# Conformer stage: how the depthwise taps on VectorE are spread around the gating steps, and where the last weight split sits

A Trainium2 kernel in Tile, reviewed for correctness before it was run.

## The reference

~~~python
import jax, jax.numpy as jnp
from jax import lax
import numpy as np
D_MODEL = 1024
BATCH = 1
SEQ = 512
DEPTH = 2
N_RET_HEADS = 4
RET_HEAD_DIM = 128
RET_WIDTH = N_RET_HEADS * RET_HEAD_DIM
POOL_WINDOWS = (2, 4, 8, 16)
POOL_GROUP_DIM = 128
POOL_WIDTH = len(POOL_WINDOWS) * POOL_GROUP_DIM
MIX_WIDTH = RET_WIDTH + POOL_WIDTH
IN_WIDTH = 4 * RET_WIDTH + POOL_WIDTH
CHUNK = 128
ROPE_BASE = 10000.0
CONV_WIDTH = 31
D_FF = -(-8 * D_MODEL // (3 * 256)) * 256
EPS = 1e-6
N_EVEN = (DEPTH + 1) // 2
N_ODD = DEPTH // 2
kernel_name = "retention_pool_conformer_hybrid"
def rms_norm(x, g):
    x32 = x.astype(jnp.float32)
    y = x32 * lax.rsqrt(jnp.mean(x32 * x32, axis=-1, keepdims=True) + EPS)
    return (y * g).astype(x.dtype)
def rope(t, positions):
    half = t.shape[-1] // 2
    inv_freq = ROPE_BASE ** (-jnp.arange(half, dtype=jnp.float32) / half)
    ang = positions.astype(jnp.float32)[..., None] * inv_freq
    cos = jnp.cos(ang)[:, :, None, :]
    sin = jnp.sin(ang)[:, :, None, :]
    t1, t2 = t[..., :half], t[..., half:]
    return jnp.concatenate([t1 * cos - t2 * sin, t1 * sin + t2 * cos], axis=-1)
def retention(q, k, v, positions):
    B, S, H, Dh = q.shape
    n_chunks = S // CHUNK
    q = rope(q, positions)
    k = rope(k, positions) * (Dh ** -0.5)
    log_gamma = jnp.log1p(-(2.0 ** (-5.0 - jnp.arange(H, dtype=jnp.float32))))
    idx = jnp.arange(CHUNK, dtype=jnp.float32)
    rel = idx[:, None] - idx[None, :]
    decay_mask = jnp.where(rel >= 0, jnp.exp(log_gamma[:, None, None] * jnp.maximum(rel, 0.0)), 0.0)
    q_decay = jnp.exp(log_gamma[:, None] * (idx + 1.0))
    k_decay = jnp.exp(log_gamma[:, None] * (CHUNK - 1.0 - idx))
    chunk_decay = jnp.exp(log_gamma * CHUNK)
    def to_chunks(t):
        return t.reshape(B, n_chunks, CHUNK, H, Dh).transpose(0, 3, 1, 2, 4)
    qc, kc, vc = to_chunks(q), to_chunks(k), to_chunks(v)
    scores = jnp.einsum('bhncd,bhnmd->bhncm', qc, kc) * decay_mask[:, None]
    o_intra = jnp.einsum('bhncm,bhnme->bhnce', scores, vc)
    kv = jnp.einsum('bhnmd,bhnme->nbhde', kc * k_decay[:, None, :, None], vc)
    def step(state, kv_n):
        return state * chunk_decay[None, :, None, None] + kv_n, state
    _, prev_states = lax.scan(step, jnp.zeros((B, H, Dh, Dh), jnp.float32), kv)
    o_cross = jnp.einsum('bhncd,nbhde->bhnce', qc * q_decay[:, None, :, None], prev_states)
    return (o_intra + o_cross).transpose(0, 2, 3, 1, 4).reshape(B, S, H, Dh)
def multiscale_pool(u, pool_w, pool_scale):
    B, S, _ = u.shape
    u32 = u.astype(jnp.float32)
    cs0 = jnp.pad(jnp.cumsum(u32, axis=1), ((0, 0), (1, 0), (0, 0)))
    t = jnp.arange(S)
    outs = []
    for gi, w in enumerate(POOL_WINDOWS):
        c = cs0[:, :, gi * POOL_GROUP_DIM:(gi + 1) * POOL_GROUP_DIM]
        lower = jnp.pad(c[:, :S + 1 - w], ((0, 0), (w - 1, 0), (0, 0)))
        count = jnp.minimum(t + 1, w).astype(jnp.float32)[None, :, None]
        y = (c[:, 1:] - lower) / count - u32[:, :, gi * POOL_GROUP_DIM:(gi + 1) * POOL_GROUP_DIM]
        outs.append(jnp.einsum('bsc,cd->bsd', y.astype(u.dtype), pool_w[gi]))
    return jnp.concatenate(outs, axis=-1) * pool_scale
def retention_pool_mixer(h, positions, w_in, ret_norm_g, pool_w, pool_scale, w_out):
    B, S, _ = h.shape
    proj = h @ w_in
    q, k, v, g, u = jnp.split(proj, [RET_WIDTH, 2 * RET_WIDTH, 3 * RET_WIDTH, 4 * RET_WIDTH], axis=-1)
    def heads(t):
        return t.reshape(B, S, N_RET_HEADS, RET_HEAD_DIM).astype(jnp.float32)
    o = retention(heads(q), heads(k), heads(v), positions)
    mu = jnp.mean(o, axis=-1, keepdims=True)
    var = jnp.mean(jnp.square(o - mu), axis=-1, keepdims=True)
    o = ((o - mu) * lax.rsqrt(var + EPS)).reshape(B, S, RET_WIDTH) * ret_norm_g
    ret_out = (jax.nn.silu(g.astype(jnp.float32)) * o).astype(h.dtype)
    pool_out = multiscale_pool(u, pool_w, pool_scale).astype(h.dtype)
    return jnp.concatenate([ret_out, pool_out], axis=-1) @ w_out
def conformer_conv(h, w_pw1, b_pw1, w_dw, b_dw, ln_g, ln_b, w_pw2, b_pw2):
    a, gate = jnp.split(h @ w_pw1 + b_pw1, 2, axis=-1)
    u = a * jax.nn.sigmoid(gate)
    dw = lax.conv_general_dilated(
        u, w_dw[:, None, :], window_strides=(1,), padding=((CONV_WIDTH - 1, 0),),
        dimension_numbers=('NWC', 'WIO', 'NWC'), feature_group_count=D_MODEL) + b_dw
    d32 = dw.astype(jnp.float32)
    mu = jnp.mean(d32, axis=-1, keepdims=True)
    var = jnp.mean(jnp.square(d32 - mu), axis=-1, keepdims=True)
    z = (d32 - mu) * lax.rsqrt(var + EPS) * ln_g + ln_b
    z = jax.nn.silu(z).astype(h.dtype)
    return z @ w_pw2 + b_pw2
def swiglu(h, w_gate, w_up, w_down):
    return (jax.nn.silu(h @ w_gate) * (h @ w_up)) @ w_down
def setup_inputs(seed: int = 0) -> dict:
    key = jax.random.key(seed)
    ks = jax.random.split(key, 24)
    f32 = jnp.float32
    def dense(k, shape, fan_in):
        return jax.random.normal(k, shape, f32) * (fan_in ** -0.5)
    def gain(k, shape):
        return 1.0 + 0.05 * jax.random.normal(k, shape, f32)
    def bias(k, shape):
        return 0.01 * jax.random.normal(k, shape, f32)
    return {
        "x": jax.random.normal(ks[0], (BATCH, SEQ, D_MODEL), f32),
        "positions": jnp.broadcast_to(jnp.arange(SEQ, dtype=jnp.int32), (BATCH, SEQ)),
        "mixer_norm_g": gain(ks[1], (DEPTH, D_MODEL)),
        "ffn_norm_g": gain(ks[2], (DEPTH, D_MODEL)),
        "final_norm_g": gain(ks[3], (D_MODEL,)),
        "ret_w_in": dense(ks[4], (N_EVEN, D_MODEL, IN_WIDTH), D_MODEL),
        "ret_norm_g": gain(ks[5], (N_EVEN, RET_WIDTH)),
        "pool_w": dense(ks[6], (N_EVEN, len(POOL_WINDOWS), POOL_GROUP_DIM, POOL_GROUP_DIM), POOL_GROUP_DIM),
        "pool_scale": gain(ks[7], (N_EVEN, POOL_WIDTH)),
        "mix_w_out": dense(ks[8], (N_EVEN, MIX_WIDTH, D_MODEL), MIX_WIDTH),
        "conv_w_pw1": dense(ks[9], (N_ODD, D_MODEL, 2 * D_MODEL), D_MODEL),
        "conv_b_pw1": bias(ks[10], (N_ODD, 2 * D_MODEL)),
        "conv_w_dw": dense(ks[11], (N_ODD, CONV_WIDTH, D_MODEL), CONV_WIDTH),
        "conv_b_dw": bias(ks[12], (N_ODD, D_MODEL)),
        "conv_ln_g": gain(ks[13], (N_ODD, D_MODEL)),
        "conv_ln_b": bias(ks[14], (N_ODD, D_MODEL)),
        "conv_w_pw2": dense(ks[15], (N_ODD, D_MODEL, D_MODEL), D_MODEL),
        "conv_b_pw2": bias(ks[16], (N_ODD, D_MODEL)),
        "ffn_w_gate": dense(ks[17], (DEPTH, D_MODEL, D_FF), D_MODEL),
        "ffn_w_up": dense(ks[18], (DEPTH, D_MODEL, D_FF), D_MODEL),
        "ffn_w_down": dense(ks[19], (DEPTH, D_FF, D_MODEL), D_FF),
    }
def reference(x, positions, mixer_norm_g, ffn_norm_g, final_norm_g, ret_w_in, ret_norm_g,
              pool_w, pool_scale, mix_w_out, conv_w_pw1, conv_b_pw1, conv_w_dw, conv_b_dw,
              conv_ln_g, conv_ln_b, conv_w_pw2, conv_b_pw2, ffn_w_gate, ffn_w_up, ffn_w_down):
    h = x
    for layer in range(DEPTH):
        i = layer // 2
        hn = rms_norm(h, mixer_norm_g[layer])
        if layer % 2 == 0:
            h = h + retention_pool_mixer(hn, positions, ret_w_in[i], ret_norm_g[i],
                                         pool_w[i], pool_scale[i], mix_w_out[i])
        else:
            h = h + conformer_conv(hn, conv_w_pw1[i], conv_b_pw1[i], conv_w_dw[i], conv_b_dw[i],
                                   conv_ln_g[i], conv_ln_b[i], conv_w_pw2[i], conv_b_pw2[i])
        h = h + swiglu(rms_norm(h, ffn_norm_g[layer]), ffn_w_gate[layer], ffn_w_up[layer], ffn_w_down[layer])
    return rms_norm(h, final_norm_g)
_drawn_inputs = setup_inputs
def setup_inputs(seed=0):
    import zlib
    import numpy as np
    out = dict(_drawn_inputs(seed))
    spreads = {}
    factors = {'ret_norm_g': 2.747,
     'conv_b_pw1': 8.0,
     'conv_b_dw': 6.593,
     'conv_ln_b': 22.095,
     'conv_b_pw2': 8.0,
     'pool_scale': 2.719,
     'conv_ln_g': 3.551}
    for name, (base, spread) in spreads.items():
        noise = np.random.default_rng([zlib.crc32(name.encode()), seed]).standard_normal(out[name].shape)
        drawn = base * np.exp(spread * noise) if base else spread * noise
        out[name] = __import__('jax').numpy.asarray(drawn.astype(out[name].dtype))
    for name, factor in factors.items():
        out[name] = (out[name] * factor).astype(out[name].dtype)
    return out
~~~

## The kernel before

This version passed the check below.

Parts that the change does not touch are left out, as marked.

~~~python
import itertools
from contextlib import ExitStack
import numpy as np
import concourse.bass as bass
import concourse.tile as tile
from concourse import mybir
from concourse._compat import with_exitstack
F32 = mybir.dt.float32
F32R = mybir.dt.float32r
I32 = mybir.dt.int32
AF = mybir.ActivationFunctionType
ALU = mybir.AluOpType
PSUM = bass.MemoryType.PSUM
P = 128
D = 1024
S = 512
KT = D // P
NT = S // P
H = 4
DFF = 2816
FT = DFF // P
FH = FT // 2
NSTD = 4
GROUPS = [range(h + i, h + j) for h in (0, FH) for i, j in ((0, 3), (3, 7), (7, 11))]
CW = 31
EPS = 1e-6
CHUNK = 2048
AHEAD = 1
WARM = 9
FULL = slice(0, S)
NDVE = 3
HALVES = (slice(0, S // 2), slice(S // 2, S))
_VEC = {}
# ... lines 34 to 38 left out
NVEC = _at
_CON = {}
# ... lines 41 to 44 left out
NCON = _at
TWO_PI = 6.283185307179586476925286766559
S1 = 2048.0
MAGIC = 12582912.0
# ... lines 49 to 68 left out
def trunk(ctx: ExitStack, tc: tile.TileContext, a: dict):
    nc = tc.nc
    const = ctx.enter_context(tc.tile_pool(name="const", bufs=1))
    sm = ctx.enter_context(tc.tile_pool(name="sm", bufs=2))
    res = ctx.enter_context(tc.tile_pool(name="res", bufs=1))
    wp = ctx.enter_context(tc.tile_pool(name="wp", bufs=AHEAD + 1))
    xp = ctx.enter_context(tc.tile_pool(name="xp", bufs=1))
    wk = ctx.enter_context(tc.tile_pool(name="wk", bufs=2))
    pmm = ctx.enter_context(tc.tile_pool(name="pmm", bufs=3, space=PSUM))
    paux = ctx.enter_context(tc.tile_pool(name="paux", bufs=2, space=PSUM))
    vec = const.tile([P, NVEC], F32, name="vec")
    con = const.tile([P, NCON], F32, name="con")
    vg = const.tile([P, KT], F32, name="vg")
# ... lines 82 to 87 left out
    warm = sm.tile([P, 1], F32, tag="warm", name="warm", bufs=1)
# ... lines 89 to 103 left out
    def start_load():
# ... lines 105 to 109 left out
        raw = wp.tile([P, CHUNK], F32, tag="wr", name=f"wr{i}", bufs=AHEAD + 1)
# ... lines 111 to 117 left out
    BESIDE = (48, 16)
    def split_tiles(i, beside=False):
        t = wp.tile([P, P + 2 * CHUNK], F32R, tag=f"w{i % 2}", name=f"w{i}", bufs=1)
# ... lines 121 to 142 left out
    def chunk(name, j, ahead=AHEAD):
# ... lines 144 to 146 left out
        while state["next"] <= min(i + ahead, len(plan) - 1):
            for _ in split_load():
                pass
        return ready.pop((name, j))
    def mm3(out, wh, wl, xh, xl, start, stop):
        nc.tensor.matmul(out, lhsT=wh, rhs=xh, start=start, stop=False)
        nc.tensor.matmul(out, lhsT=wh, rhs=xl, start=False, stop=False)
        nc.tensor.matmul(out, lhsT=wl, rhs=xh, start=False, stop=stop)
    def feature_major(ps, wh, wl, xh, xl, cols=FULL, between={}, ks=range(KT)):
        for k in ks:
            if k in between:
# ... lines 158 to 178 left out
    X = res.tile([P, KT, S], F32, name="X")
# ... lines 180 to 182 left out
    def norm_input(k, gain, acc, pool=None):
        pool = pool or xp
        xgh[k] = pool.tile([P, S], F32R, tag=f"xgh{k}", name=f"xgh{k}")
        xgl[k] = pool.tile([P, S], F32R, tag=f"xgl{k}", name=f"xgl{k}")
# ... lines 187 to 189 left out
    def square(k, acc):
        if k == 0:
            nc.scalar.activation(acc, X[:, 0, :], AF.Square)
        else:
            sq = wk.tile([P, S], F32, tag="sq", name=f"sq{k}")
            nc.scalar.activation(sq, X[:, k, :], AF.Square)
            nc.vector.tensor_tensor(acc, acc, sq, ALU.add)
    def rsqrt(hv, n, tag, pool=None, between=lambda: None):
        pool = pool or sm
        y = pool.tile([P, n], F32, tag=f"rs_y{tag}", name="rs_y")
        t = pool.tile([P, n], F32, tag=f"rs_t{tag}", name="rs_t")
        half = pool.tile([P, n], I32, tag=f"rs_i{tag}", name="rs_i")
# ... lines 202 to 211 left out
    def token_sums(acc, cols=FULL):
        ps = paux.tile([P, S], F32, tag="aux", name="ps_ms")
# ... lines 214 to 218 left out
    def spread(v, name, out=None):
        n = v.shape[1]
        ps = paux.tile([P, S], F32, tag="aux", name=f"ps_{name}")
# ... lines 222 to 224 left out
        if out is None:
            out = wk.tile([P, n * P], F32, tag=f"bc_{name}", name=f"bc_{name}", bufs=1)
        nc.scalar.copy(out, ps[:, :n * P])
        return out
    def inv_rms(acc):
        v = sm.tile([P, NT], F32, tag="ms", name="ms")
        nc.vector.tensor_scalar(v, token_sums(acc), 0.5 / D, 0.5 * EPS, ALU.mult, ALU.add)
        return rsqrt(v, NT, "a4")
    def new_acc():
        return wk.tile([P, S], F32, tag="acc", name="acc", bufs=1)
    def pair(name):
        return pmm.tile([P, 2, S], F32, tag="mm", name=name)
# ... lines 237 to 253 left out
    def mixer():
        with ExitStack() as m:
            mx = m.enter_context(tc.tile_pool(name="mx", bufs=1, reuse_waits="tile"))
            HP, HS = P // 2, S // 2
            posi = mx.tile([P, HS], I32, tag="u", name="posi")
            qk = [xp.tile([P, S], F32, tag=f"xgh{i}", name=f"qk{i}") for i in range(8)]
            ang = mx.tile([P, HS], F32, tag="win", name="ang", bufs=2)
            kq = mx.tile([P, HS], F32, tag="win", name="kq", bufs=2)
            cosr = mx.tile([P, S], F32, name="cosr")
            sinr = mx.tile([P, S], F32, name="sinr")
            acc = new_acc()
            pss = [pair(f"ps_qk{j}") for j in range(2)]
            raw = [wp.tile([P, CHUNK], F32, tag="wr", name=f"wr{i}", bufs=AHEAD + 1) for i in range(2)]
            ws = [split_tiles(i) for i in range(2)]
            state.update(started=2, next=2, used=2)
            for k in range(KT):
                xgh[k], xgl[k] = [mx.tile([P, S], F32R, tag=f"xg{p}{k}", name=f"xg{p}{k}") for p in "hl"]
# ... lines 271 to 285 left out
            def sq_hi(k):
                if k:
                    sqs[k] = wk.tile([P, S], F32, tag="sq", name=f"sq{k}")
# ... lines 289 to 307 left out
            def angle(n=1):
                for _ in itertools.islice(steps, n):
                    pass
            def products(i, ks):
                feature_major(pss[i], *[t.rearrange("p (k c) -> p k c", c=256) for t in ws[i]], xgh, xgl, ks=ks)
            with tc.manual_schedule(engines={mybir.EngineType.PE, mybir.EngineType.DVE, mybir.EngineType.Activation,
                                             mybir.EngineType.SP}):
# ... lines 315 to 331 left out
                idle = paux.tile([P, S], F32, tag="aux", name="ps_idle")
# ... lines 333 to 373 left out
                for i in range(2):
                    nc.scalar.copy(qk[i], pss[0][:, i, :])
                hi = split_load(1, True)
                next(hi)
# ... lines 378 to 380 left out
                for _ in hi:
                    pass
                v = sm.tile([P, NT], F32, tag="ms", name="ms")
                nc.vector.tensor_scalar(v, ps, 0.5 / D, 0.5 * EPS, ALU.mult, ALU.add)
# ... lines 385 to 387 left out
                for _ in split_load():
                    pass
                angle(20)
            nc.sync.dma_start(vec, a["vec"])
# ... lines 392 to 402 left out
            for j in range(4):
                if j > 1:
                    pss.append(pair(f"ps_qk{j}"))
                    feature_major(pss[j], *chunk("w_qk", j), xgh, xgl)
                for i in range(2):
                    q = qk[2 * j + i]
                    b = wk.tile([P, S], F32, tag="act", name="rot")
                    src = pss[j][:, i, :] if j else q
                    nc.scalar.copy(b[:HP], src[HP:])
                    nc.scalar.copy(b[HP:], src[:HP])
# ... lines 413 to 415 left out
            dec = mx.tile([P, H, S], F32, name="dec")
            nc.sync.dma_start(dec, a["dec"].rearrange("h p s -> p h s"))
            pw = wk.tile([P, 4, P], F32, tag="gu", name="pw")
            pwh = mx.tile([P, 4, P], F32R, name="pwh")
            pwl = mx.tile([P, 4, P], F32R, name="pwl")
# ... lines 421 to 424 left out
            for g in range(4):
                mh[4 + g] = mx.tile([P, S], F32R, name=f"mh{4 + g}")
                ml[4 + g] = mx.tile([P, S], F32R, name=f"ml{4 + g}")
            def pool_group(gi, ps):
                w = (2, 4, 8, 16)[gi]
                u = mx.tile([P, P + S], F32, tag="u", name="u")[:, :16 + S]
# ... lines 431 to 433 left out
                while d < w:
                    nxt = mx.tile([P, P + S], F32, tag="win", name="win", bufs=2)[:, :16 + S]
# ... lines 436 to 438 left out
                y = wk.tile([P, S], F32, tag="act", name="y")
# ... lines 440 to 442 left out
                yh = mx.tile([P, S], F32R, tag="yh", name="yh")
                yl = mx.tile([P, S], F32R, tag="yl", name="yl")
                split(yh, yl, y)
                po = paux.tile([P, S], F32, tag="aux", name=f"ps_p{gi}")
# ... lines 447 to 454 left out
            def token_major(name, evac):
                pss = [pair(f"ps_{name}{i}") for i in range(2)]
                for j in range(2):
                    wh, wl = chunk(f"w_{name}", j)
                    for t2 in range(2):
                        for k in range(4):
                            kk = 4 * j + k
                            for t in range(2):
                                o = pss[t2][:, t, :]
                                ts = slice((2 * t2 + t) * P, (2 * t2 + t + 1) * P)
                                first, last = kk == 0, kk == KT - 1
# ... lines 466 to 468 left out
                        if j == 1:
                            for t in range(2):
                                evac(2 * t2 + t, pss[t2][:, t, :])
            qkp, scored = {}, []
            def parts(h):
                qkp[h] = []
                for i, src in enumerate((qk[h], qk[4 + h])):
                    if h % 2 == 0:
                        h_, l_ = [xp.tile([P, S], F32R, tag=f"xgl{4 + 2 * i + n}", name=f"qk{n}_{h}") for n in range(2)]
                    elif i:
                        h_, l_ = [mx.tile([P, S], F32R, tag=t, name=f"k{t}{h}") for t in ("yh", "yl")]
                    else:
                        h_, l_ = [mx.tile([P, P + S], F32R, tag="win", name=f"q{n}_{h}", bufs=2)[:, :S] for n in range(2)]
                    split(h_, l_, src)
                    qkp[h] += [h_, l_]
            def scores(h):
                qh, ql, kh, kl = qkp.pop(h)
                sT = []
                for j in range(NT):
                    n = S - j * P
                    ps = paux.tile([P, S], F32, tag="aux", name=f"ps_s{h}{j}")
# ... lines 490 to 494 left out
                    s = mx.tile([P, n], F32, tag=f"sT{j}", name=f"sT{h}{j}", bufs=2)
# ... lines 496 to 501 left out
            v = [xp.tile([P, S], F32, tag=f"xgl{t}", name=f"v{t}") for t in range(NT)]
            token_major("v", lambda t, ps: nc.vector.tensor_scalar_mul(v[t], ps, rtok[:, t:t + 1]))
            pos_ = [pair(f"ps_o{i}") for i in range(2)]
            for h in range(H):
# ... lines 506 to 515 left out
            ret = [xp.tile([P, S], F32, tag=f"xgl{t}", name=f"ret{t}") for t in range(NT)]
            st = mx.tile([P, NT * H, 6], F32, name="st")
            ag = mx.tile([P, NT * H, 2], F32, name="ag")
# ... lines 519 to 527 left out
            var = mx.tile([P, NT * H], F32, name="var")
# ... lines 529 to 534 left out
            def gate(t, ps):
                sg = xp.tile([P, S], F32, tag=f"xgl{4 + t}", name=f"sg{t}")
# ... lines 537 to 541 left out
            def turned(k):
                pt = paux.tile([P, S], F32, tag="aux", name=f"ps_t{k}")
                for t in range(NT):
                    nc.tensor.transpose(pt[:, t * P:(t + 1) * P], ret[t][:, k * P:(k + 1) * P], ident)
                mh[k] = mx.tile([P, S], F32R, tag=f"xgh{k}", name=f"mh{k}")
                ml[k] = mx.tile([P, S], F32R, tag=f"xgl{k}", name=f"ml{k}")
                split_scaled(mh[k], ml[k], pt, V("ret_g", k))
            for j2 in range(2):
                ws = [chunk("w_o", 2 * j2 + jj) for jj in range(2)]
                pss = [pair(f"ps_wo{2 * j2 + jj}") for jj in range(2)]
                for ks in ((4, 5, 6, 7), (0, 1, 2, 3)):
                    for jj in range(2):
                        wh, wl = ws[jj]
                        for k in ks:
                            for n in turns.pop((jj, k), ()):
                                turned(n)
                            for i in range(2):
                                mm3(pss[jj][:, i, :], wh[:, k, i * P:(i + 1) * P], wl[:, k, i * P:(i + 1) * P],
                                    mh[k], ml[k], k == 4, k == 3)
                for jj in range(2):
                    add_residual(2 * j2 + jj, pss[jj], lambda k: V("ffn_g", k), acc)
            return acc
    def ffn(layer, acc, gain):
        with tc.tile_pool(name=f"fx{layer}", bufs=1, reuse_waits="tile") as fx, \
                tc.tile_pool(name=f"fl{layer}", bufs=1, reuse_waits="tile") as fl, \
                tc.tile_pool(name=f"fh{layer}", bufs=1, reuse_waits="tile") as fh, \
                tc.tile_pool(name=f"fe{layer}", bufs=1, reuse_waits="tile") as fe, \
                tc.tile_pool(name=f"ff{layer}", bufs=1, reuse_waits="tile") as ff, \
                tc.manual_schedule(engines={mybir.EngineType.PE, mybir.EngineType.DVE, mybir.EngineType.Activation}):
            for pool, n in ((fe, P - BESIDE[0]), (ff, BESIDE[0] - BESIDE[1])):
                gap = pool.tile([P, n], F32, tag="gap", name=f"gap{layer}")
                nc.vector.memset(gap[:1, :1], 0.0)
            return ffn_in(layer, acc, gain, fx, fl, fh, fe, ff)
    def ffn_in(layer, acc, gain, fx, fl, fh, fe, ff):
        A, B = HALVES
        HS = S // 2
        Q = 4 * P
# ... lines 579 to 585 left out
        def load_gu(f):
            if NSTD <= f < FT:
                raw_g[f] = wp.tile([P, CHUNK], F32, tag="wr", name=f"wg{layer}_{f}", bufs=AHEAD + 1)
                nc.sync.dma_start(raw_g[f], a[f"w_gu{layer}"][f])
        def load_dn(s):
# ... lines 591 to 595 left out
            raw_d[s] = fx.tile([P, 2, 4 * P], F32, tag="dr", name=f"dr{layer}_{s}", bufs=2)
# ... lines 597 to 606 left out
        def plain_hi(f):
            if f >= FT:
                return
            if f % 2 == NSTD % 2:
                t = [q.tile([P, 3 * Q], F32R, tag=g, name=f"{g}{layer}_{f}") for q, g in ((fe, "eh"), (ff, "el"))]
# ... lines 612 to 626 left out
        SUMS = {1: (1, 1), 2: (0, 0), 3: (0, 1), 4: (1, 0)}
# ... lines 628 to 637 left out
        def dn_tiles(s):
# ... lines 639 to 643 left out
            elif late:
                dn[s] = [q.tile([P, 3 * Q], F32R, tag=g, name=f"{g}{layer}d{s}")[:, i:i + 2 * Q]
                         for q, g, i in zip((fe, ff), ("eh", "el"), BESIDE)]
            else:
                dn[s] = [fx.tile([P, 2 * Q], F32R, tag=g, name=f"{g}{layer}d{s}") for g in ("dh", "dl")]
# ... lines 649 to 666 left out
        def scaled(k):
            xg[k] = wk.tile([P, 4, HS], F32, tag="gu", name=f"xg{k}")
# ... lines 669 to 671 left out
        def combined(k):
            g, r = xg[k], fx.tile([P, 3, HS], F32, tag="xr", name=f"xr{k}")
# ... lines 674 to 677 left out
            if k % 2 == 0:
                t4.append(fx.tile([P, 2, HS], F32, tag="hl", name=f"t4_{k}", bufs=8))
            nc.vector.scalar_tensor_tensor(t4[k // 2][:, k % 2, :], r[:, 1, :], -1.0, b21, ALU.mult, ALU.subtract)
            th[k] = fh.tile([P, 3 * HS], F32R, tag=f"th{k}", name=f"th{layer}_{k}")
            tl[k] = fl.tile([P, 3 * HS], F32R, tag=f"tl{k}", name=f"tl{layer}_{k}")
# ... lines 683 to 700 left out
        def whole(k0, cols):
            return lambda k: (xgh[k0 + k][:, cols], xgl[k0 + k][:, cols])
        def part(i):
            s = slice(i * HS, (i + 1) * HS)
            return lambda k: (th[k][:, s], tl[k][:, s])
        def store_hidden(f, s, t, sign=None):
            if sign is None:
# ... lines 708 to 710 left out
            hh[f] = fx.tile([P, S], F32R, tag="hh", name=f"hh{f}", bufs=8)
            hl[f] = fx.tile([P, S], F32R, tag="hl", name=f"hl{f}", bufs=8)
            nc.scalar.copy(hh[f], s)
            return lambda: nc.vector.tensor_tensor(hl[f], s, hh[f].bitcast(F32), ALU.subtract)
        def hidden(f, ps):
            t = wk.tile([P, 2, S], F32, tag="gu", name="gu")
            s = wk.tile([P, S], F32, tag="act", name="act")
# ... lines 718 to 723 left out
            yield
        def down(ps, s, i, ks, cols=FULL, out=None):
            n, j = steps[s]
            g = GROUPS[n]
# ... lines 728 to 738 left out
        def cycle(f, before):
            s = f - first
            x, y = [pair(f"ps_{n}{f}")[:, 0, :HS] for n in "xy"]
            z = paux.tile([P, S], F32, tag="aux", name=f"ps_z{f}")[:, :HS]
            sn = [wk.tile([P, 2, HS], F32, tag="sq", name=f"sn{i}") for i in range(2)]
            g = wk.tile([P, 2, S], F32, tag="gu", name="gu")
            sil = wk.tile([P, S], F32, tag="act", name="act")
# ... lines 746 to 781 left out
            store_hidden(f, sil, g[:, 1, :])()
            return lambda: add_piece(s, ps)
        f0 = NSTD
        ps = [pair("ps_gu0")]
# ... lines 786 to 801 left out
        ps.append(pair("ps_gu1"))
        feature_major(ps[1], *w, xgh, xgl, between={5: lambda: row.update(rb=spread(r, "rms"))})
        combined_lo(2)
        combined(3)
# ... lines 806 to 842 left out
        next(h3)
        before = lambda: add_piece(0, p0)
        for f in range(NSTD, FT):
            before = cycle(f, before)
# ... lines 847 to 849 left out
        weights(s0)
        before = lambda: add_piece(s0 - 1, ps)
        nacc = new_acc()
        if gain is None:
            finish(s0, before, steps, nacc, weights, piece, add_piece, down)
            return nacc
        for j in range(4):
# ... lines 857 to 861 left out
            if j == 2:
                for _ in split_load(2):
                    pass
            before = lambda s=s, ps=ps_: add_piece(s, ps, gain, nacc)
        before()
        return nacc
    def finish(s0, before, steps, acc, weights, piece, add_piece, down):
        A, B = HALVES
        HS = S // 2
        pts, stats = {}, {}
        def squared(k, cols):
            sq = wk.tile([P, cols.stop - cols.start], F32, tag="sq", name="sqf")
# ... lines 874 to 893 left out
        def sums(cols, parts, first=True, last=True):
            if first:
                stats[cols.start] = paux.tile([P, S], F32, tag="aux", name="ps_fs")
# ... lines 897 to 900 left out
        def row_rsqrt(cols):
            v = sm.tile([P, 2], F32, tag="ms2", name="ms")
            nc.vector.tensor_scalar(v, stats[cols.start][:, :2], 0.5 / D, 0.5 * EPS, ALU.mult, ALU.add)
            return rsqrt(v, 2, "a2")
        def scale_row(t, i, r, vector):
            o = wk.tile([P, S], F32, tag=("act", "gu")[vector], name="o")
# ... lines 907 to 911 left out
            nc.sync.dma_start(a["out"][t * P:(t + 1) * P, i * S:(i + 1) * S], o)
        pss = [piece(s0)]
        before()
        weights(s0 + 1)
        pss.append(piece(s0 + 1))
        add_piece(s0, pss[0])
        weights(s0 + 2)
        weights(s0 + 3)
        nc.scalar.activation(acc, X[:, 0, :], AF.Square)
        add_squares(squared(1, FULL), FULL)
        pa = bank(pair("ps_ta")[:, 0, :])
        half_piece(pa, s0 + 2, 0, A)
        half_piece(pa, s0 + 2, 1, A)
        add_piece(s0 + 1, pss[1])
        add_squares(squared(2, FULL), FULL)
        sq = squared(3, FULL)
        tail_add(pa, s0 + 2, A)
        add_squares(sq, FULL)
        for k in (4, 5):
            add_squares(squared(k, A), A)
        gains((0, 1), FULL)
        pc = bank(paux.tile([P, S], F32, tag="aux", name="ps_tc"))
        half_piece(pc, s0 + 3, 0, A)
# ... lines 935 to 939 left out
        half_piece(pb, s0 + 2, 1, B)
        gains((2, 3), FULL)
        gains((4, 5, 6, 7), A)
        sums(A, [acc[:, A]] + sqa)
# ... lines 944 to 947 left out
        pd = [bank(paux.tile([P, S], F32, tag="aux", name=f"ps_td{i}")) for i in range(2)]
# ... lines 949 to 975 left out
    def conv(acc):
        with ExitStack() as m:
            cx = m.enter_context(tc.tile_pool(name="cx", bufs=1, reuse_waits="tile"))
            cw = m.enter_context(tc.tile_pool(name="cw", bufs=2, reuse_waits="tile"))
            W = CW + S
            HS = S // 2
            d = cx.tile([P, KT, S], F32, name="d")
            zf = [cx.tile([P, 4 * S], F32, tag=f"zl{i}", name=f"zf{i}") for i in range(2)]
            zls = [None] * KT
            zh = cx.tile([P, KT, S], F32R, name="zh")
            dsum = new_acc()
            mus = cx.tile([P, S], F32, name="mus")
            lrs = cx.tile([P, S], F32, name="lrs")
            us, Rs, dgs = {}, {}, {}
            def gated(j, ps, cols, between=lambda: None, load=()):
                n = cols.stop - cols.start
                if j not in us:
                    us[j] = zf[0][:, :W] if j == 2 else cw.tile([P, W], F32, tag="uv" if j < 2 else "u", name=f"u{j}")
                    nc.vector.memset(us[j][:, :CW], 0.0)
                t = wk.tile([P, 2, n], F32, tag="gu", name="gu")
                s = wk.tile([P, n], F32, tag="act", name="act")
# ... lines 997 to 999 left out
                for _ in load:
                    pass
                nc.vector.scalar_tensor_tensor(us[j][:, CW + cols.start:CW + cols.stop], t[:, 0, :], V("b_pw1", j), s,
                                               ALU.add, ALU.mult)
            def to_rows(j, cols):
                if j not in Rs:
                    Rs[j] = (cw.tile([P, 4, 28 + S], F32, tag="R", name=f"R{j}") if j != 5 else
# ... lines 1007 to 1012 left out
            def diagonals(j):
                if j < 5:
                    dgs[j] = cw.tile([P, 4, 8, 32], F32, tag="dg", name=f"dg{j}")
# ... lines 1016 to 1022 left out
            def conv_tile(j, cols, between={}, ps=None):
                ps = ps if ps is not None else paux.tile([P, S], F32, tag="aux", name=f"ps_c{j}")
# ... lines 1025 to 1033 left out
            PV = (0, NDVE)
            s1 = dsum
            s2 = cx.tile([P, S], F32, name="s2")
# ... lines 1037 to 1039 left out
            def second_sums(j, cols):
                sq = s2 if j == PV[0] else wk.tile([P, cols.stop - cols.start], F32, tag="sq", name="sqc")
                nc.scalar.activation(sq, d[:, j, cols], AF.Square)
                def add():
                    if j != PV[0]:
                        nc.vector.tensor_tensor(s2[:, cols], s2[:, cols], sq, ALU.add)
                return add
            def pivot_tile(j, ps, cols, later=False):
                dj = d[:, j, cols]
                nc.vector.scalar_tensor_tensor(dj, ps, V("b_dw", j), piv[:, cols], ALU.add, ALU.subtract)
                nc.vector.tensor_tensor(s1[:, cols], s1[:, cols], dj, ALU.add)
                rest = second_sums(j, cols)
                return rest if later else rest()
            def two(ap):
                return ap.unsqueeze(1).to_broadcast([P, 2, HS])
            def stats(cols):
                p1, p2 = token_sums(s1, cols), token_sums(s2, cols)
                mean = sm.tile([P, 2], F32, tag="lm", name="mean", bufs=1)
                var = sm.tile([P, 2], F32, tag="lv", name="var", bufs=1)
                t = sm.tile([P, 2], F32, tag="lt", name="msq", bufs=1)
                nc.vector.tensor_scalar_mul(mean, p1, 1.0 / D)
                nc.vector.tensor_scalar(var, p2, 0.5 / D, 0.5 * EPS, ALU.mult, ALU.add)
                nc.vector.scalar_tensor_tensor(t, mean, 0.5, mean, ALU.mult, ALU.mult)
                nc.vector.tensor_tensor(var, var, t, ALU.subtract)
                return mean, rsqrt(var, 2, "a2")
            def centre(j, cols):
                dj = d[:, j:j + 2, cols]
                nc.vector.tensor_tensor(dj, dj, two(mus[:, cols]), ALU.subtract)
            def swish(j, cols):
                dj = d[:, j:j + 2, cols]
                nc.vector.tensor_tensor(dj, dj, two(lrs[:, cols]), ALU.mult)
                for i in (j, j + 1):
                    nc.scalar.activation(d[:, i, cols], d[:, i, cols], AF.Silu, scale=V("ln_g", i), bias=V("ln_b", i))
            def z_hi(j, cols):
                nc.scalar.copy(zh[:, j:j + 2, cols], d[:, j:j + 2, cols])
            def z_lo(j, cols):
                if zls[j] is None:
                    t = cx.tile([P, 4, S], F32R, tag=f"zl{j // 4}", name=f"zl{j // 4}")
                    zls[j:j + 4] = [t[:, k, :] for k in range(4)]
                    zl[j // 4] = t
                nc.vector.tensor_tensor(zl[j // 4][:, j % 4:j % 4 + 2, cols], d[:, j:j + 2, cols], zh[:, j:j + 2, cols].bitcast(F32),
                                        ALU.subtract)
            row = {}
            def pivot_sum():
                nc.vector.tensor_tensor(dsum, d[:, PV[0], :], d[:, PV[1], :], ALU.add)
                row["sum"] = token_sums(dsum)
            def pivot_mean():
                row["piv"] = sm.tile([P, NT], F32, tag="lp", name="piv", bufs=1)
                nc.vector.tensor_scalar_mul(row["piv"], row["sum"], 1.0 / (2 * P))
            def into_sums(j, between=lambda: None):
                dj = d[:, j, :]
                nc.vector.tensor_tensor(dj, dj, piv, ALU.subtract)
                if j not in PV:
                    nc.vector.tensor_tensor(s1, s1, dj, ALU.add)
                rest = second_sums(j, FULL)
                between()
                rest()
            order = [0] * 11 + [1, 0] * 5 + [0, 1] + [2, 0] * 14 + [2, 1] * 17 + [1] * 8
            taps = iter([(j, order[:n].count(j)) for n, j in enumerate(order)])
            def some_taps(n):
                for j, q in itertools.islice(taps, n):
                    o, src = d[:, j, :], us[j][:, 1 + q:1 + q + S]
                    if q == 0:
                        nc.vector.tensor_scalar(o, src, V("dwc", CW * j), V("b_dw", j), ALU.mult, ALU.add)
                    else:
                        nc.vector.scalar_tensor_tensor(o, src, V("dwc", CW * j + q), o, ALU.mult, ALU.add)
            A, B = HALVES
            zhs = [zh[:, k, :] for k in range(KT)]
            zl = {}
            def note(name, f, *args):
                row[name] = f(*args)
            def split_next(pieces=1):
                for _ in split_load(pieces):
                    pass
            def split_rest():
                i = state["next"]
                state["next"] += 1
                name, j, kt, c = plan[i]
                raw = raws.pop(i)
                wh, wl = split_tiles(i, (name, j) in halved)
                ready[(name, j)] = [x.rearrange("p (k c) -> p k c", c=c) for x in (wh, wl)]
                for at in (slice(0, CHUNK // 2), slice(CHUNK // 2, CHUNK)):
                    nc.scalar.copy(wh[:, at], raw[:, at])
                    nc.scalar.mul(wl[:, at], wh[:, at].bitcast(F32), -1.0)
                    nc.gpsimd.dma_start(wl[:, at], raw[:, at], accum_op=ALU.add)
                    yield
            def one_tap():
                some_taps(1)
            def proj(j, between={}):
                pss[j] = pair(f"ps_pw{j}")
                feature_major(pss[j], *chunk("w_pw1", j, 0), xgh, xgl, between=between)
            def out_proj(w, j, cols):
                for i, q in enumerate((q0, q1)):
                    c = slice(2 * P * i, 2 * P * (i + 1))
                    high_first(q, w[0][:, :, c], w[1][:, :, c], zhs, zls, cols, range(j, j + 2), j // 4 * 4)
            pss = {}
            for j in range(NDVE, KT):
                diagonals(j)
            with tc.manual_schedule(engines={mybir.EngineType.PE, mybir.EngineType.DVE, mybir.EngineType.Activation,
                                             mybir.EngineType.SP}):
                start_load()
                split_next()
                start_load()
                start_load()
                proj(0, {7: lambda: note("r", inv_rms, acc)})
                for _ in split_rest():
                    pass
                proj(1, {2: lambda: note("rb", spread, row["r"], "rms")})
                rb = row["rb"]
                start_load()
                gated(0, pss[0], FULL)
                some_taps(9)
                rest = split_rest()
                next(rest)
                proj(2)
                some_taps(1)
                gated(1, pss[1], FULL, one_tap, rest)
                start_load()
                some_taps(10)
                rest = split_rest()
                next(rest)
                proj(3)
                some_taps(1)
                gated(2, pss[2], FULL, one_tap, rest)
                start_load()
                some_taps(10)
                rest = split_rest()
                next(rest)
                proj(4)
                some_taps(1)
                gated(3, pss[3], FULL, one_tap, rest)
                to_rows(3, FULL)
                start_load()
                some_taps(10)
                rest = split_rest()
                next(rest)
                proj(5)
                some_taps(1)
                gated(4, pss[4], FULL, one_tap, rest)
                to_rows(4, FULL)
                start_load()
                some_taps(10)
                rest = split_rest()
                next(rest)
                c3 = conv_tile(3, FULL)
                some_taps(1)
                gated(5, pss[5], FULL, one_tap, rest)
                start_load()
                to_rows(5, FULL)
                bias_tile(3, c3)
                some_taps(15)
                proj(6)
                rest = split_rest()
                next(rest)
                pivot_sum()
                some_taps(1)
                pivot_mean()
                gated(6, pss[6], FULL, one_tap, rest)
                to_rows(6, FULL)
                start_load()
                c4 = conv_tile(4, FULL, {5: lambda: spread(row["piv"], "mu", piv)})
                some_taps(4)
                nc.vector.scalar_tensor_tensor(s1, piv, -2.0, dsum, ALU.mult, ALU.add)
                for i in PV:
                    into_sums(i, lambda: some_taps(2))
                proj(7)
                some_taps(9)
                into_sums(2)
                c5 = conv_tile(5, FULL)
                gated(7, pss[7], FULL)
                for cols in HALVES:
                    to_rows(7, cols)
                nc.scalar.activation(warm, warm, AF.Silu)
                some_taps(NDVE * CW)
                into_sums(1)
                pivot_tile(4, c4, FULL)
                p6, p7 = [pair(f"ps_c{j}") for j in (6, 7)]
                c6 = conv_tile(6, A, ps=p6[:, 0, :])
                pivot_tile(5, c5, FULL)
                for _ in split_rest():
                    pass
                c7 = conv_tile(7, A, ps=p7[:, 0, :])
                pivot_tile(6, c6, A)
                pivot_tile(7, c7, A)
                c6 = conv_tile(6, B, ps=p6[:, 1, :], between={3: lambda: note("A", stats, A), 7: lambda: spread(row["A"][0], "mu", mus[:, A])})
                centre(0, A)
                c7 = conv_tile(7, B, ps=p7[:, 1, :], between={2: lambda: spread(row["A"][1], "lrs", lrs[:, A])})
                swish(0, A)
                z_hi(0, A)
                centre(2, A)
                rest = pivot_tile(6, c6, B, True)
                swish(2, A)
                z_hi(2, A)
                z_lo(0, A)
                rest()
                centre(4, A)
                swish(4, A)
                z_hi(4, A)
                z_lo(2, A)
                rest = pivot_tile(7, c7, B, True)
                centre(6, A)
                rest()
                swish(6, A)
                z_hi(6, A)
                w0 = chunk("w_pw2", 0, 0)
                w1 = chunk("w_pw2", 1, 0)
                q0, q1 = [pair(f"ps_p2{j}") for j in range(2)]
                out_proj(w0, 0, A)
                out_proj(w0, 2, A)
                z_lo(4, A)
                note("B", stats, B)
                out_proj(w1, 4, A)
                spread(row["B"][0], "mu", mus[:, B])
                spread(row["B"][1], "lrs", lrs[:, B])
                z_lo(6, A)
                out_proj(w1, 6, A)
                centre(0, B)
                swish(0, B)
                z_hi(0, B)
                centre(2, B)
                swish(2, B)
                z_hi(2, B)
                centre(4, B)
                z_lo(0, B)
                swish(4, B)
                z_hi(4, B)
                centre(6, B)
                z_lo(2, B)
                swish(6, B)
                z_hi(6, B)
                z_lo(4, B)
                z_lo(6, B)
                for w, j in ((w0, 0), (w0, 2), (w1, 4), (w1, 6)):
                    out_proj(w, j, B)
                split_next(4)
            nacc = new_acc()
            for j in range(4):
                ps = (q0, q1)[j] if j < 2 else pair(f"ps_p2{j}")
                if j >= 2:
                    feature_major(ps, *chunk("w_pw2", j, 0 if j == 2 else AHEAD), zhs, zls)
                add_residual(j, ps, lambda k: V("ffn_g", 8 + k), nacc, bias=lambda k: V("b_pw2", k))
            return nacc
    acc = mixer()
    acc = ffn(0, acc, lambda k: V("mix_g", 8 + k))
    acc = conv(acc)
    acc = ffn(1, acc, None)
def _chunks(w, cols, kt=None):
    K, M = w.shape
    kt = K // P if kt is None else kt
    n = K // (kt * P)
    a = w.reshape(n, kt, P, M // cols, cols).transpose(0, 3, 2, 1, 4)
    return np.ascontiguousarray(a).reshape(n * (M // cols), P, kt * cols)
def _paired(a, b):
    K, M = a.shape
    return np.stack([a.reshape(K, M // P, P), b.reshape(K, M // P, P)], 2).reshape(K, 2 * M)
def _cols(v):
    return np.asarray(v).reshape(-1, P).T
def _constants():
    f = np.float32
    con = np.zeros((P, NCON), f)
    idx = np.arange(P)
    o = _CON["ident"][0]
    con[idx, o + idx] = 1.0
    con[idx, _CON["mask32"][0] + idx % 32] = 1.0
    half = P // 2
    inv = f(10000.0) ** (-np.arange(half, dtype=f) / f(half))
    con[:, _CON["invf"][0]] = np.tile(inv.astype(f), 2)
    con[:, _CON["ones"][0]] = 1.0
    for g, w in enumerate((2, 4, 8, 16)):
        o = _CON["invc"][0] + 16 * g
        con[:, o:o + 16] = (f(1.0) / np.minimum(np.arange(16) + 1, w).astype(f))[None]
# ... lines 1311 to 1314 left out
def kernel(**inputs):
# ... lines 1316 to 1344 left out
    for name, v in ins.items():
        v = np.ascontiguousarray(v)
        arrays[f"in_{name}"] = v
        args[name] = nc.dram_tensor(f"in_{name}", v.shape, mybir.dt.from_np(v.dtype), kind="ExternalInput").ap()
    args["out"] = nc.dram_tensor("out_0", (S, D), F32, kind="ExternalOutput").ap()
# ... lines 1350 to 1354 left out
~~~

## The change

The change rebalances VectorE work in the conformer stage. Each gating step from `gated(1)` to `gated(6)` now runs two depthwise taps, not one, while it waits for ScalarE's sigmoid, and for each of them a later block of taps is shortened by one so that the total stays the same. The last `split_rest()` moves behind the first-half pivot tiles, so its ScalarE copies no longer delay the squares that feed the layer-norm sums.

~~~diff
--- before.py
+++ after.py
@@ -1122,10 +1122,10 @@
                     nc.scalar.copy(wh[:, at], raw[:, at])
                     nc.scalar.mul(wl[:, at], wh[:, at].bitcast(F32), -1.0)
                     nc.gpsimd.dma_start(wl[:, at], raw[:, at], accum_op=ALU.add)
                     yield
-            def one_tap():
-                some_taps(1)
+            def two_taps():
+                some_taps(2)
             def proj(j, between={}):
                 pss[j] = pair(f"ps_pw{j}")
                 feature_major(pss[j], *chunk("w_pw1", j, 0), xgh, xgl, between=between)
             def out_proj(w, j, cols):
@@ -1152,59 +1152,59 @@
                 rest = split_rest()
                 next(rest)
                 proj(2)
                 some_taps(1)
-                gated(1, pss[1], FULL, one_tap, rest)
+                gated(1, pss[1], FULL, two_taps, rest)
                 start_load()
-                some_taps(10)
+                some_taps(9)
                 rest = split_rest()
                 next(rest)
                 proj(3)
                 some_taps(1)
-                gated(2, pss[2], FULL, one_tap, rest)
+                gated(2, pss[2], FULL, two_taps, rest)
                 start_load()
-                some_taps(10)
+                some_taps(9)
                 rest = split_rest()
                 next(rest)
                 proj(4)
                 some_taps(1)
-                gated(3, pss[3], FULL, one_tap, rest)
+                gated(3, pss[3], FULL, two_taps, rest)
                 to_rows(3, FULL)
                 start_load()
-                some_taps(10)
+                some_taps(9)
                 rest = split_rest()
                 next(rest)
                 proj(5)
                 some_taps(1)
-                gated(4, pss[4], FULL, one_tap, rest)
+                gated(4, pss[4], FULL, two_taps, rest)
                 to_rows(4, FULL)
                 start_load()
-                some_taps(10)
+                some_taps(9)
                 rest = split_rest()
                 next(rest)
                 c3 = conv_tile(3, FULL)
                 some_taps(1)
-                gated(5, pss[5], FULL, one_tap, rest)
+                gated(5, pss[5], FULL, two_taps, rest)
                 start_load()
                 to_rows(5, FULL)
                 bias_tile(3, c3)
-                some_taps(15)
+                some_taps(14)
                 proj(6)
                 rest = split_rest()
                 next(rest)
                 pivot_sum()
                 some_taps(1)
                 pivot_mean()
-                gated(6, pss[6], FULL, one_tap, rest)
+                gated(6, pss[6], FULL, two_taps, rest)
                 to_rows(6, FULL)
                 start_load()
                 c4 = conv_tile(4, FULL, {5: lambda: spread(row["piv"], "mu", piv)})
                 some_taps(4)
                 nc.vector.scalar_tensor_tensor(s1, piv, -2.0, dsum, ALU.mult, ALU.add)
                 for i in PV:
-                    into_sums(i, lambda: some_taps(2))
+                    into_sums(i, two_taps)
                 proj(7)
-                some_taps(9)
+                some_taps(8)
                 into_sums(2)
                 c5 = conv_tile(5, FULL)
                 gated(7, pss[7], FULL)
                 for cols in HALVES:
@@ -1215,13 +1215,13 @@
                 pivot_tile(4, c4, FULL)
                 p6, p7 = [pair(f"ps_c{j}") for j in (6, 7)]
                 c6 = conv_tile(6, A, ps=p6[:, 0, :])
                 pivot_tile(5, c5, FULL)
-                for _ in split_rest():
-                    pass
                 c7 = conv_tile(7, A, ps=p7[:, 0, :])
                 pivot_tile(6, c6, A)
                 pivot_tile(7, c7, A)
+                for _ in split_rest():
+                    pass
                 c6 = conv_tile(6, B, ps=p6[:, 1, :], between={3: lambda: note("A", stats, A), 7: lambda: spread(row["A"][0], "mu", mus[:, A])})
                 centre(0, A)
                 c7 = conv_tile(7, B, ps=p7[:, 1, :], between={2: lambda: spread(row["A"][1], "lrs", lrs[:, A])})
                 swish(0, A)
~~~

## The check

The check is the build for the chip, then a run in the instruction-level simulator with its race detector on. The run must end, and the outputs must be finite and agree with the reference within bounds. The ways it can end:

A. it passes
B. a data race: two accesses to the same memory (SBUF, PSUM or DRAM) that nothing orders, a PSUM bank conflict among them
C. a semaphore race: a wait that different increments can meet, or an increment or clear that is not ordered with a wait and can change what the wait sees
D. deadlock or hang: instructions wait on each other for ever, whether the build finds the cycle, the simulator stops, or the run times out
E. NaN or inf turns up in an output or on the way
F. wrong values: finite, but they differ from the reference by more than the check allows
G. a read of memory that was never written or still holds another tile's data, or an access out of bounds
H. the build refuses the kernel: no space, an operand or instruction that the hardware rules do not allow, or a check of the builder such as low-precision accumulation
I. the chip stops the program with an error

## The review, before the run

**Tap sequence against its inputs (riskiest).** `some_taps` draws from one iterator over `order = [0] * 11 + [1, 0] * 5 + [0, 1] + [2, 0] * 14 + [2, 1] * 17 + [1] * 8`, which the diff leaves alone. Entries 0 to 10 are tile 0, entry 11 is `(1, 0)`, and entry 23 is `(2, 0)`. Each tap reads `us[j][:, 1 + q:1 + q + S]`.

`us[j]` is filled in `gated` by two writes. The memset covers `us[j][:, :CW]`, columns 0 to 30. The final `scalar_tensor_tensor` covers `CW + cols.start` onward, columns 31 to 542. The `between` call lies in the elided lines after `t` and `s` are allocated, so it precedes the `load` loop and that final write.

Before the change:
- `some_taps(9)` and `some_taps(1)` take entries 0 to 9.
- `gated(1, ..., one_tap, rest)` takes entry 10, the last leading tile-0 tap.
- Entry 11 runs only after `us[1]` is complete. The 11 leading zeros fit this exactly.

After the change:
- `gated(1, ..., two_taps, rest)` takes entries 10 and 11 inside `between`.
- Entry 11 is tile 1, q = 0, so it reads `us[1][:, 1:513]`.
- Only columns 1 to 30 are written at that point. Columns 31 to 512, 482 per partition, are not.

The same happens at the next step. After `gated(1)` the count is 12, then 9 and 1 make 22, and `gated(2)` takes entries 22 and 23. Entry 23 is `(2, 0)`, which reads `us[2]` before its product is written.

**Can ordering rescue it?** No. The block is a `manual_schedule` that includes VectorE, and both accesses are VectorE instructions in code order. Tile sees a read followed by a write, so it protects the write from the read, not the reverse. There is no cycle, so no deadlock.

**What the bytes hold.** `u1` has its own `uv` slot in `cw`. That pool opens after the mixer and first FFN pools closed, and those were large, so the bytes most likely belong to an earlier tile. The memset claims only 31 columns. The simulator refuses such a read; if the bytes were never written they are NaN. Had the read been allowed, tile 1 would lose its q = 0 contribution and take junk in its place.

**Other tap counts.** The running totals after `gated(1)` to `gated(6)` are 12, 24, 36, 48, 60 and 77. Then 4, 2 + 2 and 8 give 93, which equals 3 × 31, so no tap is lost. Tile 0 ends at entry 50, and `pivot_sum()` runs after 74 taps, safe. Tile 2 ends at entry 83, before `into_sums(2)`, safe. Tile 1 is complete before `into_sums(1)`, safe.

**`into_sums(i, two_taps)`.** Same as the lambda it replaces.

**Moved `split_rest()`.** It still takes the same chunk, since no `start_load` or other split lies between the old and new places. It still runs before `chunk("w_pw2", 0, 0)`. The weight slot `w{i % 2}` was last read by an already issued projection. Within it, copy, negated copy and accumulating DMA share the same tiles, so Tile orders them.

**PSUM.** The `p6`, `p7` and `paux` allocations keep their order, and first-half and second-half outputs use separate banks of each pair. No new pressure.

**Shapes, dtypes, space.** No tile is added and no operand changes shape.

**Least trust:** `gated(1, pss[1], FULL, two_taps, rest)`, where the second tap crosses into tile 1 one step too early.

Chances: A 3%, B 2%, C 0.5%, D 1%, E 6%, F 5%, G 81%, H 1%, I 0.5%.

Forecast: G

## The result

The version read memory that it had not written, or went out of bounds.

~~~text
RuntimeError: Attempt to read data for sbuf tensor u1_5193 (id: 552) accessed memory that's potentially conflicting with
  - th0_0_1621 (line 681, id: 221)
  - th0_1_1629 (line 681, id: 224)
~~~

## The repair

A later version passed the same check. Against the failing version:

~~~diff
--- before.py
+++ after.py
@@ -1088,19 +1088,19 @@
                 nc.vector.tensor_scalar_mul(row["piv"], row["sum"], 1.0 / (2 * P))
             def into_sums(j, between=lambda: None):
                 dj = d[:, j, :]
                 nc.vector.tensor_tensor(dj, dj, piv, ALU.subtract)
                 if j not in PV:
                     nc.vector.tensor_tensor(s1, s1, dj, ALU.add)
                 rest = second_sums(j, FULL)
                 between()
                 rest()
-            order = [0] * 11 + [1, 0] * 5 + [0, 1] + [2, 0] * 14 + [2, 1] * 17 + [1] * 8
+            order = [0] * 12 + [1, 0] * 4 + [1, 0, 1, 0] + [2, 0] * 13 + [2, 1] * 18 + [1] * 7
             taps = iter([(j, order[:n].count(j)) for n, j in enumerate(order)])
             def some_taps(n):
                 for j, q in itertools.islice(taps, n):
                     o, src = d[:, j, :], us[j][:, 1 + q:1 + q + S]
                     if q == 0:
                         nc.vector.tensor_scalar(o, src, V("dwc", CW * j), V("b_dw", j), ALU.mult, ALU.add)
                     else:
                         nc.vector.scalar_tensor_tensor(o, src, V("dwc", CW * j + q), o, ALU.mult, ALU.add)
             A, B = HALVES
~~~

## Why

**The fault.** The tap order and the points where taps are drawn no longer agree. `some_taps` draws from one iterator over `order`, which the change left as `[0] * 11 + [1, 0] * 5 + [0, 1] + [2, 0] * 14 + ...`. In that list entries 0 to 10 are tile 0, and entry 11 is tile 1 with q = 0.

**The count.** `some_taps(9)` and `some_taps(1)` take entries 0 to 9. Then `gated(1, pss[1], FULL, two_taps, rest)` draws two more from inside `gated`, entries 10 and 11. The passing version drew only entry 10 there, and entry 11 came after `gated(1)` had returned.

**What entry 11 finds.** The tap reads `us[j][:, 1 + q:1 + q + S]`, which is columns 1 to 512 of `u1`. Inside `gated`, the memset has written columns 0 to 30. The product that starts at `CW + cols.start`, column 31, is issued after `between` has run. So columns 31 to 512, 482 of the 512 read, have no write before them in code order. VectorE is one of the engines under `manual_schedule`, so the code order stands.

**The message.** The memset is the first write of `u1`, so the tile already has its slot. The rest of that slot still carries the record of earlier tiles. The tool names `th0_0` and `th0_1` at line 681, which is `th[k] = fh.tile(...)` in the layer 0 FFN, whose pool closed before the conformer stage. The simulator refuses to read bytes that still belong to them.

**The same mistake once more.** Twenty-two entries are drawn before `gated(2)` runs its two taps, so those are entries 22 and 23. Entry 23 is `(2, 0)`, which reads `us[2]` before its product. The run stopped at `u1`, so this second read is not run.

**The repair.** It changes only the `order` line, to `[0] * 12 + [1, 0] * 4 + [1, 0, 1, 0] + [2, 0] * 13 + [2, 1] * 18 + [1] * 7`.

- `[0] * 12` makes entries 10 and 11 both tile 0. The first tile 1 tap is entry 12, drawn after `gated(1)`.
- `[1, 0] * 4 + [1, 0, 1, 0]` fills entries 12 to 23. Entries 22 and 23 become tiles 1 and 0, and the first tile 2 tap is entry 24, drawn after `gated(2)`.
- The other counts rebalance the list: 93 entries, 31 for each tile. Tile 0 now ends at entry 49, before `pivot_sum()` at 74 taps. Tile 2 ends at entry 84, before `into_sums(2)` at 93.

This cures the fault: each tap now follows the write of the input it reads. It does not merely quiet the check.

**What the repair leaves in place.** The repaired version keeps `two_taps`, the blocks shortened by one, the moved `split_rest()` and `into_sums(i, two_taps)`, and it passes.

**What is not settled.** The message does not name the reading instruction or its columns. Entry 11 is the first tap on `u1` in code order, and a repair confined to `order` removes the error, so the tap stream is the reader.

## On a chip

Yes, by the code: the tap at entry 11 would read whatever earlier tiles, `th0_0` and `th0_1` among them, left under columns 31 to 512 of `u1`, and tile 1 would carry that in place of its true q = 0 product, giving wrong values with nothing to report it. No chip run is shown.

## The review in hindsight

The review was right in letter and cause. The deciding step was numbering the entries of `order` and running the draw count through each `gated` call: "`gated(1, ..., two_taps, rest)` takes entries 10 and 11 inside `between`", against a memset that covers only columns 0 to 30. It also found the second crossing at `(2, 0)`, which the run never reached and the repair also removes.

Its guess that the bytes "most likely belong to an earlier tile" was borne out by `th0_0` and `th0_1`, from the first FFN it pointed to. Its clearance of the moved `split_rest()` fits the passing version, which keeps that move. There is no real flaw to name.

## What to carry to other kernels

When work is drawn from a shared iterator at several call sites, a correct total proves nothing about order. After changing how many items any site draws, renumber the list and check, at every site, that the item drawn there has its inputs already written.

Pay most attention to draws made in a callback inside the routine that produces those inputs. A partial write such as a padding memset gives a tile its slot, but the remaining columns can still belong to an earlier tile.
